# A change to a kernel

A Trainium2 kernel in raw Bass. Each change is traced through the code before it is run; then its result is given, and at the end why.

## The inputs

From the reference program:

~~~python
D_MODEL = 1024
BATCH = 1
SEQ = 256
DEPTH = 2
CHUNK = 64
EPS = 1e-6
PLE_DIM = 256
BRANCH_W = 512
N_BRANCH = 3
GLA_HEADS = 4
GLA_DK = 64
GLA_DV = 128
GLA_RANK = 16
GLA_TAU = 16.0
SB_HEADS = 8
SB_HD = 64
SB_QBLOCK = 128
SWA_QHEADS = 8
SWA_KVHEADS = 2
SWA_GROUP = SWA_QHEADS // SWA_KVHEADS
SWA_HD = 64
SWA_WINDOW = 128
SWA_NCHUNKS = SWA_WINDOW // CHUNK
REL_BUCKETS = 32
REL_MAX_DIST = 128
D_FF = 4 * D_MODEL
IN_SPLITS = (
    GLA_HEADS * GLA_DK,
    GLA_HEADS * GLA_DK,
    GLA_HEADS * GLA_DV,
    GLA_HEADS * GLA_DV,
    GLA_RANK,
    SB_HEADS * SB_HD,
    SB_HEADS * SB_HD,
    SB_HEADS * SB_HD,
    SWA_QHEADS * SWA_HD,
    SWA_KVHEADS * SWA_HD,
    SWA_KVHEADS * SWA_HD,
    N_BRANCH * D_MODEL,
)
IN_WIDTH = sum(IN_SPLITS)
kernel_name = "hybrid_gla_stickbreak_swa_block"
_drawn_inputs = setup_inputs
def setup_inputs(seed: int = 0) -> dict:
    key = jax.random.key(seed)
    ks = jax.random.split(key, 18)
    f32 = jnp.float32
    def nrm(k, shape, scale):
        return jax.random.normal(k, shape, f32) * scale
    return {
        "x": nrm(ks[0], (BATCH, SEQ, D_MODEL), 1.0),
        "p": nrm(ks[1], (DEPTH, BATCH, SEQ, PLE_DIM), 1.0),
        "norm_mix": 1.0 + nrm(ks[2], (DEPTH, D_MODEL), 0.05),
        "w_in": nrm(ks[3], (DEPTH, D_MODEL, IN_WIDTH), D_MODEL ** -0.5),
        "w_a2": nrm(ks[4], (DEPTH, GLA_RANK, GLA_HEADS * GLA_DK), GLA_RANK ** -0.5),
        "b_a": nrm(ks[5], (DEPTH, GLA_HEADS * GLA_DK), 0.1),
        "gla_norm": 1.0 + nrm(ks[6], (DEPTH, GLA_HEADS * GLA_DV), 0.05),
        "sinks": nrm(ks[7], (DEPTH, SWA_QHEADS), 1.0),
        "rel_bias": nrm(ks[8], (REL_BUCKETS, SWA_QHEADS), 0.5),
        "w_branch": nrm(ks[9], (DEPTH, N_BRANCH, BRANCH_W, D_MODEL), BRANCH_W ** -0.5),
        "w_out": nrm(ks[10], (DEPTH, D_MODEL, D_MODEL), D_MODEL ** -0.5),
        "norm_mlp": 1.0 + nrm(ks[11], (DEPTH, D_MODEL), 0.05),
        "w_up": nrm(ks[12], (DEPTH, D_MODEL, D_FF), D_MODEL ** -0.5),
        "w_down": nrm(ks[13], (DEPTH, D_FF, D_MODEL), D_FF ** -0.5),
        "norm_ple": 1.0 + nrm(ks[14], (DEPTH, D_MODEL), 0.05),
        "w_ple": nrm(ks[15], (DEPTH, PLE_DIM, D_MODEL), PLE_DIM ** -0.5),
        "w_ple_gate": nrm(ks[16], (DEPTH, D_MODEL, D_MODEL), D_MODEL ** -0.5),
        "norm_final": 1.0 + nrm(ks[17], (D_MODEL,), 0.05),
    }
def setup_inputs(seed=0):
    import zlib
    import numpy as np
    out = dict(_drawn_inputs(seed))
    spreads = {}
    factors = {'b_a': 3.446, 'gla_norm': 2.852, 'sinks': 8.0, 'norm_ple': 6.916}
    for name, (base, spread) in spreads.items():
        noise = np.random.default_rng([zlib.crc32(name.encode()), seed]).standard_normal(out[name].shape)
        drawn = base * np.exp(spread * noise) if base else spread * noise
        out[name] = __import__('jax').numpy.asarray(drawn.astype(out[name].dtype))
    for name, factor in factors.items():
        out[name] = (out[name] * factor).astype(out[name].dtype)
    return out
~~~

## The kernel

This version passes the check below. Parts that the changes do not touch are left out, as marked.

~~~python
import math
from contextlib import ExitStack
import numpy as np
import concourse.bass as bass
from concourse import mybir
F32 = mybir.dt.float32
F32R = mybir.dt.float32r
I32 = mybir.dt.int32
ALU = mybir.AluOpType
ACT = mybir.ActivationFunctionType
AX = mybir.AxisListType
P = 128
D, S, DEPTH = 1024, 256, 2
DT = D // P
RB = S // P
CHUNK, NC = 64, S // 64
EPS = 1e-6
PLE = 256
BW = 512
BT = BW // P
FF = 4 * D
FT = FF // P
REL_BUCKETS, REL_MAX = 32, 128
SPLITS = dict(qa=256, ka=256, va=512, ra=512, alr=16, qb=512, kb=512, vb=512, qc=512, kc=128, vc=128, gate=3 * D)
# ... lines 25 to 28 left out
IN_WIDTH = _c
RANK = 16
SCALE = 64 ** -0.5
TAU = 16.0
MASKED = -3e38
UNITS = []
UNIT_OF = {}
def _add(name, *units):
    UNIT_OF[name] = len(UNITS)
    UNITS.extend(units)
def _cols(matrix, sub, kt, first, width, step):
    return [(matrix, sub, 0, kt, c, step) for c in range(first, first + width, step)]
# ... lines 41 to 51 left out
_add("ple", ("w_ple", None, 0, PLE // P, 0, D))
_add("pleg", *_cols("w_ple_gate", None, DT, 0, D, 256))
U = len(UNITS)
KIND = [max((n for n in UNIT_OF if UNIT_OF[n] <= u), key=lambda n: UNIT_OF[n]) for u in range(U)]
WITHIN = [u - UNIT_OF[KIND[u]] for u in range(U)]
DOWN_K = FT // DT
ROW_MAJOR = ("va", "vb")
BY_VECTOR = ("qa", "ka", "branch0", "branch1", "branch2", "out", "up", "down", "pleg")
GROUPS = []
for _u in range(U):
    _k = KIND[_u]
    if _k == "ple" or (_k == "down" and WITHIN[_u] % DOWN_K != DOWN_K - 1):
        continue
    _e = "vector" if _k in BY_VECTOR else "scalar"
    if _k.startswith("branch"):
        GROUPS += [(_u, 2 * WITHIN[_u], _e), (_u, 2 * WITHIN[_u] + 1, _e)]
    elif _k == "down":
        GROUPS.append((_u, WITHIN[_u] // DOWN_K, _e))
    else:
        GROUPS.append((_u, WITHIN[_u], _e))
G = len(GROUPS)
ENDS = [1 + KIND[u].startswith("branch") + 3 * (KIND[u] == "ple") for u in range(U)]
DONE = [sum(ENDS[:u + 1]) for u in range(U)]
GROUPS_OF = {u: [g for g in range(G) if GROUPS[g][0] == u] for u in range(U)}
GROUP_DONE = [DONE[GROUPS[g][0]] - (g != GROUPS_OF[GROUPS[g][0]][-1]) for g in range(G)]
ORDINAL = [sum(1 for h in range(g + 1) if GROUPS[h][2] == GROUPS[g][2]) for g in range(G)]
N_FREED = {e: sum(1 for g in GROUPS if g[2] == e) for e in ("scalar", "vector")}
RAW = 3
SPLIT = 3
BANKS = 2
V_BA, V_GLA, V_MLP, V_PLE, V_MIX, V_SINK = 0, 2, 6, 14, 22, 30
NV = 38
TURNED = 30
VECTORS = ((V_BA, 2, "b_a"), (V_GLA, 4, "gla_norm"), (V_MLP, 8, "norm_mlp"), (V_PLE, 8, "norm_ple"), (V_MIX, 8, "norm_mix"))
ROUNDS = 4
TILE = 384
SPLIT_FIRST = [UNIT_OF["out"] + n for n in range(3)] + [10, 11]
WIN_LOGITS = [10, 13, 17, 21]
WIN_TURN = [12, 15, 19, 23]
WIN_OUT = [13, 16, 20, 24]
STICK_LOGITS = [14, 18, 22, 27]
STICK_BETWEEN = [16, 20, 24, 29]
STICK_OUT = [17, 21, 25, 30]
def t5_bucket(rel):
    half = REL_BUCKETS // 2
    exact = half // 2
    ret = half if rel > 0 else 0
    n = abs(rel)
    if n < exact:
        return ret + n
    large = exact + int(np.float32(np.log(np.float32(n) / np.float32(exact)))
                        / np.float32(math.log(REL_MAX / exact)) * np.float32(half - exact))
    return ret + min(large, half - 1)
WIN = 192
RELS = 320
C_ID, C_TRI, C_SB, C_GLA, C_SCAN = 0, 128, 256, 384, 512
C_KEEP = 768
C_WIN, C_HOT = 768, 768 + WIN
C_ALL = C_HOT + RELS
# ... lines 111 to 125 left out
    def __init__(self, sem, per_layer):
        self.sem, self.per_layer = sem, per_layer
    def now(self, i, n):
        return i * self.per_layer + (self.per_layer + n)
    def past(self, i, n):
        return i * self.per_layer + n
def build(nc, A, out):
    with ExitStack() as ctx:
        region = None
        def sb(name, shape, dt=F32, where=None):
            return (where or ctx).enter_context(nc.sbuf_tensor(name, shape, dt))
        def sem(name):
            return ctx.enter_context(nc.semaphore(name))
        pair = [ctx.enter_context(nc.psum_tensor(f"pair{j}", [P, 2, 512], F32)) for j in range(4)]
        M = [pair[b // 2][:, b % 2, :] for b in range(6)]
        ring = [pair[3][:, b, :] for b in range(BANKS)]
# ... lines 142 to 171 left out
        ident = const[:, C_ID:C_ID + P]
# ... lines 173 to 221 left out
        go = h[:, 0:4, :]
# ... lines 223 to 226 left out
        toep_dram = nc.dram_tensor("toeplitz", (8, RELS), F32, kind="Internal").ap()
        load_x = [sem(f"load_x{half}") for half in range(2)]
        load_ident, load_vec, load_rel, load_late, load_fin = (sem("load_" + n) for n in ("ident", "vec", "rel", "late", "fin"))
        setup_pe, setup_act, setup_dve, setup_pool = (sem(n) for n in ("setup_pe", "setup_act", "setup_dve", "setup_pool"))
# ... lines 231 to 252 left out
        sig = {n: Signal(sem(n), c) for n, c in per.items() if c}
        def freed(e, i, g, last_layer=False):
            s = sig["freed_" + GROUPS[g][2]]
            e.wait_ge(s.sem, s.past(i, ORDINAL[g]) if last_layer else s.now(i, ORDINAL[g]))
        def on(e, name, i, n):
            e.wait_ge(sig[name].sem, sig[name].now(i, n))
        def before(e, name, i, n):
            e.wait_ge(sig[name].sem, sig[name].past(i, n))
        def alone(e):
            e.sem_inc(waited, 1)
        def tick(ins, name):
            return ins.then_inc(sig[name].sem, 1)
        block = ctx.enter_context(nc.Block())
        @block.sync
        def _(sp):
# ... lines 268 to 287 left out
            s = sig["products_done"]
            sp.wait_ge(s.sem, s.past(DEPTH, DONE[UNIT_OF["ple"] - 1]))
            sp.dma_start(fin_g[:], A["norm_final"].unsqueeze(0).broadcast_to([P, D])).then_inc(load_fin, 16)
            for n in range(2 * RB):
# ... lines 292 to 297 left out
        def _(pe):
            def three(dst, hi, lo, m_hi, m_lo, start, stop):
                nc.tensor.matmul(dst, hi, m_hi, start=start, stop=False, skip_group_check=True)
                nc.tensor.matmul(dst, hi, m_lo, start=False, stop=False, skip_group_check=True)
                return nc.tensor.matmul(dst, lo, m_hi, start=False, stop=stop, skip_group_check=True)
            def mm(dst, lhsT, rhs, start=True, stop=True):
                return nc.tensor.matmul(dst, lhsT, rhs, start=start, stop=stop, skip_group_check=True)
            pe.wait_ge(load_ident, 16)
# ... lines 306 to 311 left out
            pe.wait_ge(load_vec, 16 * len(VECTORS))
            nc.tensor.transpose(M[4][:, 0:DEPTH * TURNED], vec_rows[:], ident[0:DEPTH * TURNED, 0:DEPTH * TURNED]).then_inc(setup_pe, 1)
            pe.wait_ge(load_rel, 32)
            mm(M[5][0:8, 0:RELS], rel_w[:], set_c[0:REL_BUCKETS, WIN:WIN + RELS]).then_inc(setup_pe, 1)
            with pe.Fori(0, DEPTH) as i:
                def mean_of_squares(n):
                    e = pe
                    if n == 0:
                        before(e, "sq_sum_ready", i, 6)
                        before(e, "squares", i, 12)
                    else:
                        on(e, "sq_sum_ready", i, 2 * n)
                        on(e, "squares", i, 4 * n)
                    for j, t in enumerate((sq_sum[:, 0], sq_sum[:, 1], sq[:, 0], sq[:, 1])):
                        last = mm(M[5][:, 0:S], mean_d[:], t, start=j == 0, stop=j == 3)
                    tick(last, "mean_done")
                def unit(u):
# ... lines 329 to 337 left out
                    elif kind.startswith("branch"):
                        b = int(kind[-1])
                        a_hi, a_lo = o_hi[b], o_lo[b]
                        if n == 0:
                            on(pe, f"o_lo_ready{b}", i, 1 if b == 0 else ROUNDS)
                    elif kind == "down":
                        a_hi, a_lo = u_hi, u_lo
                    elif kind == "ple":
                        a_hi, a_lo = p_hi, p_lo
                        on(pe, "p_hi_ready", i, 1)
                        on(pe, "p_lo_ready", i, 1)
                    groups = GROUPS_OF[u]
                    for j in range(w // 256):
                        if kind == "ple":
                            dst = M[j]
                        else:
                            g = groups[j] if groups else GROUPS_OF[u + DOWN_K - 1 - n % DOWN_K][0]
                            dst = ring[g % BANKS]
                            if kind != "down" or n % DOWN_K == 0:
                                if g >= BANKS:
                                    freed(pe, i, g - BANKS)
                                else:
                                    freed(pe, i, max(v for v in range(G) if v % BANKS == g), last_layer=True)
                        first = kind != "down" or n % DOWN_K == 0
                        end = kind != "down" or n % DOWN_K == DOWN_K - 1
                        for k in range(kt):
                            if j == 0 and n == 0:
                                if k % 2:
                                    pass
                                elif kind == "qa":
                                    before(pe, "x_lo_ready", i, 8 + k // 2 + 1)
                                elif kind in ("up", "pleg"):
                                    on(pe, "x_lo_ready", i, (0 if kind == "up" else 4) + k // 2 + 1)
                                elif kind == "va":
                                    on(pe, "h_lo_ready", i, k // 2 + 1)
                                elif kind == "out":
                                    on(pe, "merged_lo", i, k // 2 + 1)
                            if kind == "down" and n < DOWN_K and k % 2 == 0:
                                on(pe, "u_lo_ready", i, (n * DT + k) // 2 + 1)
                            for m in range(2):
                                st = first and k == 0 and m == 0
                                sp_ = end and k == kt - 1
                                if kind in ROW_MAJOR:
                                    break
                                c = j * 256 + m * P
                                last = three(dst[:, m * S:(m + 1) * S], hi[:, k, c:c + P], lo[:, k, c:c + P],
                                             a_hi[:, k0 + k, :], a_lo[:, k0 + k, :], st, sp_)
                            if kind in ROW_MAJOR:
                                for b in range(RB):
                                    last = three(dst[:, b * S:(b + 1) * S],
                                                 a_hi[:, k, b * P:(b + 1) * P], a_lo[:, k, b * P:(b + 1) * P],
                                                 hi[:, k, :], lo[:, k, :], k == 0 and b == 0, k == kt - 1)
                        if j < w // 256 - 1:
                            tick(last, "products_done")
                    tick(last, "products_done")
                for u in range(U):
                    if u == 1:
                        mean_of_squares(0)
                        on(pe, "alr_weights_ready", i, 1)
                        for k in range(DT):
                            last = mm(M[0][0:RANK, 0:S], w_alr[:, k, :], x[:, k, :], k == 0, k == DT - 1)
                        tick(last, "alr_done")
                    if u == UNIT_OF["up"] + 1:
                        mean_of_squares(1)
                    if u == UNIT_OF["pleg"] + 1:
                        mean_of_squares(2)
                    if u == 2:
                        on(pe, "alr_ready", i, 1)
                        for t in range(2):
                            last = mm(M[1][:, t * S:(t + 1) * S], w_a2[:, t * P:(t + 1) * P], alr[:])
                        tick(last, "decay_done")
                    if u == 5:
                        on(pe, "gla_dve", i, 8)
                        for b in range(RB):
                            for t in range(2):
                                last = nc.tensor.transpose(M[0][:, (b * 2 + t) * P:(b * 2 + t + 1) * P], k_a[:, t, b * P:(b + 1) * P], ident)
                        tick(last, "kend_turned")
                        for e in range(2):
                            for t in range(2):
                                for b in range(RB):
                                    r = slice(64 * e, 64 * e + 64)
                                    last = mm(M[2 + e][:, (t * 2 + b) * P:(t * 2 + b + 1) * P], k_dec[r, t, b * P:(b + 1) * P], q_a[r, t, b * P:(b + 1) * P])
                        tick(last, "scores_done")
                    if u == 6:
# ... lines 422 to 424 left out
                        for c in range(3):
                            r = slice(64 * (c % 2), 64 * (c % 2) + 64)
                            for t in range(2):
                                for e in range(2):
                                    at = ((c // 2) * 2 + t) * P
                                    last = mm(M[4 + c % 2][64 * e:64 * e + 64, at:at + P], k_row[r, c // 2, t, 64 * e:64 * e + 64],
                                              v_a[r, c // 2, (2 * t + e) * P:(2 * t + e + 1) * P])
                        tick(last, "dstate_done")
                    if u == 8:
                        on(pe, "gla_dve", i, 15)
                        for e in range(2):
                            for t in range(2):
                                hd = 2 * t + e
                                for b in range(RB):
                                    dst = M[2 + e]
                                    at = t * S + b * P
                                    mm(dst[:, at:at + P], v_a[:, b, hd * P:(hd + 1) * P], a_t[:, e, t, b, :], True, False)
                                    for c in range(max(2 * b, 1), 2 * b + 2):
                                        r = slice(64 * e, 64 * e + 64)
                                        last = mm(dst[:, t * S + c * CHUNK:t * S + (c + 1) * CHUNK], state[r, c - 1, t, :],
                                                  q_a[r, t, c * CHUNK:(c + 1) * CHUNK], False, c == 2 * b + 1)
                        tick(last, "gla_out_done")
# ... lines 447 to 546 left out
        def split_of(u):
            return (False, DONE[u - SPLIT]) if u >= SPLIT else (True, DONE[max(v for v in range(U) if v % SPLIT == u)])
        @block.scalar
        def _(act):
            copy = nc.scalar.activation
            act.dma_start(ident, A["constants"][:, C_ID:C_ID + P]).then_inc(load_ident, 16)
            for c0, n, name in VECTORS:
                act.dma_start(vec_rows[DEPTH * c0:DEPTH * (c0 + n), :], A[name].rearrange("l (a p) -> (l a) p", p=P)).then_inc(load_vec, 16)
            act.preload_act_table_set("natural_log_exp_and_others")
            def square(j, last_sum):
                if j >= 2:
                    act.wait_ge(sig["sq_sum_ready"].sem, last_sum)
                tick(copy(sq_sum if j == 0 else sq, x[:, 2 * j:2 * j + 2, :], ACT.Square), "squares")
            def high_of_x(j, m):
                dst, g = ((h_hi, vec[:, V_MLP:V_MLP + DT]), (h_hi, vec[:, V_PLE:V_PLE + DT]), (m_hi, g_next[:]))[m]
                for k in (2 * j, 2 * j + 1):
                    last = copy(dst[:, k, :], x[:, k, :], ACT.Copy, scale=g[:, k:k + 1])
                tick(last, "x_hi_ready")
# ... lines 565 to 568 left out
            act.wait_ge(setup_pe, 4 + 1)
            copy(vecs[:, 0:DEPTH * TURNED], M[4][:, 0:DEPTH * TURNED], ACT.Copy).then_inc(setup_act, 1)
            act.wait_ge(setup_dve, 2)
            for j in range(4):
                high_of_x(j, 2)
            square(2, sig["sq_sum_ready"].now(-1, 4 + 1))
            with act.Fori(0, DEPTH) as i:
                def split(u):
                    past, n = split_of(u)
                    s = sig["products_done"]
                    act.wait_ge(s.sem, s.past(i, n) if past else s.now(i, n))
                    r = landed[u % RAW]
                    act.wait_ge(r.sem, r.now(i, 16 * (u // RAW + 1)))
                    tick(copy(w_hi[u % SPLIT][:], raw[u % RAW][:], ACT.Copy), "hi_ready")
                def norm(n):
                    on(act, "var_ready", i, n + 1)
                    tick(copy(n_y[:], n_v[:], ACT.Ln), "root_started")
                    on(act, "root_started", i, 2 * n + 1)
                    tick(copy(n_y[:], n_y[:], ACT.Exp, scale=-0.5), "root_started")
                def high_of_h():
                    for j in range(4):
                        on(act, "h_ready", i, 2 * j + 2)
                        tick(copy(h_hi[:, 2 * j:2 * j + 2, :], h[:, 2 * j:2 * j + 2, :], ACT.Copy), "h_hi_ready")
                def empty_late(g):
                    u, n, engine = GROUPS[g]
                    kind = KIND[u]
                    f = sig["freed_vector"]
                    if kind == "branch2":
                        on(act, "merged", i, 5 + n)
                        tick(copy(m_hi[:, 2 * n:2 * n + 2, :], h[:, 2 * n:2 * n + 2, :], ACT.Copy), "merged_hi")
                    if kind == "up":
                        act.wait_ge(f.sem, f.now(i, ORDINAL[g]))
                        if n:
                            on(act, "u_lo_ready", i, n)
                        tick(copy(u_sq[:], relu[:, n % 2, :], ACT.Square), "u_sq_ready")
                        tick(copy(u_hi[:, 2 * n:2 * n + 2, :], relu[:, n % 2, :], ACT.Square), "u_hi_ready")
                    m = {"out": 0, "down": 1, "pleg": 2}.get(KIND[u])
                    if m is not None and not (m == 2 and n == 3):
                        square(n, sig["sq_sum_ready"].now(i, 2 * m + n - 1))
                def empty(g):
                    u, n, engine = GROUPS[g]
                    kind = KIND[u]
                    src = ring[g % BANKS]
                    two = src.rearrange("p (k n) -> p k n", k=2)
                    if engine == "vector":
                        f = sig["freed_vector"]
                        if kind in ("out", "down"):
                            act.wait_ge(f.sem, f.now(i, ORDINAL[g]))
                            high_of_x(n, 0 if kind == "out" else 1)
                        if kind == "pleg":
                            act.wait_ge(f.sem, f.now(i, ORDINAL[g]))
                            buf = q_b[:, 2 * (n % 2):2 * (n % 2) + 2, :]
                            tick(copy(buf, buf, ACT.Sigmoid), "ple_gate_ready")
                            on(act, "x_ready", i, n + 1)
                            high_of_x(n, 2)
                        return
                    on(act, "products_done", i, GROUP_DONE[g])
                    if kind == "kcvc":
                        for kv in range(2):
                            for half in range(2):
                                copy(k_c[64 * half:64 * half + 64, kv, :], src[64 * kv:64 * kv + 64, 0:S], ACT.Copy)
                        last = copy(v_c_t, src[:, S:2 * S], ACT.Copy)
                    else:
                        if kind.startswith("gate"):
                            b = int(kind[-1])
                            if b:
                                on(act, "freed_vector", i, ORDINAL[GROUPS_OF[UNIT_OF[f"branch{b - 1}"] + n // 2][n % 2]])
                            else:
                                on(act, "o_hi_ready0", i, 1)
                        dst = {"qa": lambda: q_a[:], "ka": lambda: k_a[:], "qb": lambda: q_b[:, 2 * n:2 * n + 2, :],
                               "kb": lambda: k_b[:, 2 * n:2 * n + 2, :], "qc": lambda: q_c[:, 2 * n:2 * n + 2, :],
                               "ra": lambda: r_t[:, 2 * n:2 * n + 2, :], "va": lambda: v_a[:, :, 256 * n:256 * n + 256],
                               "vb": lambda: v_b[:, :, 256 * n:256 * n + 256]}.get(kind, lambda: gate[:, 2 * n:2 * n + 2, :])()
                        last = copy(dst, two, ACT.Copy)
                    tick(last, "freed_scalar")
                split(0)
                split(1)
                square(3, sig["sq_sum_ready"].past(i, 6))
                act.preload_act_table_set("natural_log_exp_and_others")
                for u in range(U + 1):
                    if u == 1:
                        norm(0)
                        high_of_h()
                    if u == UNIT_OF["up"] + 1:
                        norm(1)
                    if u == UNIT_OF["pleg"] + 1:
                        split(u + 2)
                        norm(2)
                    if u and u - 1 in SPLIT_FIRST:
                        split(u + 2)
                    if u:
                        for g in GROUPS_OF[u - 1]:
                            empty(g)
                    branch_start = KIND[min(u, U - 1)].startswith("branch") and WITHIN[min(u, U - 1)] == 0
                    early = u in WIN_LOGITS or branch_start or u - 1 in SPLIT_FIRST
                    if u + 2 < U and early and u - 1 not in SPLIT_FIRST:
                        split(u + 2)
                    if u == UNIT_OF["ple"]:
                        for j in range(4):
                            on(act, "products_done", i, DONE[u] - 3 + j)
                            tick(copy(gate[:, 2 * j:2 * j + 2, :], M[j].rearrange("p (k n) -> p k n", k=2), ACT.Copy), "ple_ready")
                    if u == 2:
                        on(act, "decay_done", i, 1)
                        on(act, "vec_ready", i, 1)
                        for t in range(2):
                            tick(copy(ga[:, t, :], M[1][:, t * S:(t + 1) * S], ACT.Identity, bias=vec[:, V_BA + t:V_BA + t + 1]), "gla_act")
                        on(act, "gla_dve", i, 1)
# ... lines 676 to 685 left out
                    if u == 5:
                        on(act, "kend_turned", i, 1)
                        tick(copy(work[:, 1536:2048], M[0], ACT.Copy), "gla_act")
                    if u == 7:
                        on(act, "freed_scalar", i, ORDINAL[GROUPS_OF[UNIT_OF["ra"] + 1][0]])
                        tick(copy(r_t, r_t, ACT.Silu), "silu_ready")
                        act.preload_act_table_set("natural_log_exp_and_others")
                    if u == 8:
                        on(act, "gla_out_done", i, 1)
                        for e in range(2):
                            tick(copy(go[:, e::2, :], M[2 + e].rearrange("p (k n) -> p k n", k=2), ACT.Copy), "gla_act")
                        for e in range(2):
                            tick(copy(gc[:, e::2, :], M[2 + e].rearrange("p (k n) -> p k n", k=2), ACT.Square), "gla_act")
                    if u == 10:
                        on(act, "v_c_turned", i, 1)
                        tick(copy(v_c[:], M[2][:, 0:S].rearrange("p (b n) -> p b n", b=RB), ACT.Copy), "v_c_ready")
                        on(act, "gla_dve", i, 17)
                        tick(copy(gy, gc, ACT.Ln), "gla_act")
                        on(act, "gla_act", i, 14)
                        tick(copy(gy, gy, ACT.Exp, scale=-0.5), "gla_act")
                    if u == 12:
                        on(act, "gla_dve", i, 25)
                        tick(copy(o_hi[0], go, ACT.Copy), "o_hi_ready0")
                    if u in WIN_OUT:
                        t = WIN_OUT.index(u)
                        on(act, "win_out_done", i, t + 1)
                        tick(copy(o_hi[1][:, t, :], M[4][:, 0:S], ACT.Copy), "o_hi_ready1")
                    if u in WIN_TURN:
                        t = WIN_TURN.index(u)
                        on(act, "win_turned", i, t + 1)
                        tick(copy(win_t[:].rearrange("p e k n -> p e (k n)"), pair[0][:, :, 0:TILE], ACT.Copy), "win_act")
                    if u in WIN_LOGITS:
                        t = WIN_LOGITS.index(u)
                        on(act, "win_dve", i, 15 * t + 9)
                        for e in range(2):
# ... lines 721 to 725 left out
                    if u in STICK_OUT:
                        t = STICK_OUT.index(u)
                        on(act, "stick_out_done", i, t + 1)
                        tick(copy(o_hi[2][:, t, :], M[5][:, 0:S], ACT.Copy), "o_hi_ready2")
                    if u in STICK_LOGITS:
                        t = STICK_LOGITS.index(u)
                        on(act, "stick_logits_done", i, t + 1)
                        if t == 0:
                            on(act, "gla_dve", i, 24)
                        tick(copy(sz, pair[1][:, :, 0:TILE], ACT.Copy, scale=SCALE), "stick_act")
                        on(act, "stick_dve", i, 4 * t + 1)
                        tick(copy(sl, sl, ACT.Exp), "stick_act")
                        on(act, "stick_act", i, 4 * t + 2)
                        tick(copy(sl, sl, ACT.Ln, bias=1.0), "stick_act")
                    if u in STICK_BETWEEN:
                        t = STICK_BETWEEN.index(u)
                        on(act, "stick_dve", i, 4 * t + 4)
                        tick(copy(sl, sbeta, ACT.Exp), "stick_act")
                    if branch_start:
                        b = int(KIND[u][-1])
                        on(act, "freed_scalar", i, ORDINAL[GROUPS_OF[u - 1][0]])
                        tick(copy(gate[:], gate[:], ACT.Sigmoid), "gate_ready")
                        act.preload_act_table_set("natural_log_exp_and_others")
                    if u == UNIT_OF["out"]:
                        on(act, "p_turned", i, 1)
                        tick(copy(p_hi[:], M[0].rearrange("p (k n) -> p k n", k=2), ACT.Copy), "p_hi_ready")
                    if u + 2 < U and not early and u != UNIT_OF["pleg"] + 1:
                        split(u + 2)
                    if u:
                        for g in GROUPS_OF[u - 1]:
                            empty_late(g)
            square(3, sig["sq_sum_ready"].past(DEPTH, 6))
            act.preload_act_table_set("natural_log_exp_and_others")
            act.wait_ge(fin["dve"], 1)
            copy(y_row[:, 1, :], y_row[:, 0, :], ACT.Ln).then_inc(fin["act"], 1)
            act.wait_ge(fin["act"], 1)
            copy(y_row[:, 1, :], y_row[:, 1, :], ACT.Exp, scale=-0.5).then_inc(fin["act"], 1)
        @block.vector
        def _(dve):
            tt, ts, stt = nc.vector.tensor_tensor, nc.vector.tensor_scalar, nc.vector.scalar_tensor_tensor
            nc.vector.memset(mean_d[:], 1.0 / D)
            nc.vector.memset(mean_v[:], 1.0 / P)
            nc.vector.memset(ones[:], 1.0).then_inc(setup_dve, 1)
            nc.vector.memset(vecs[:, DEPTH * TURNED:], 1.0)
            def low_of_x(j, m):
                hi, lo, g = ((h_hi, h_lo, vec[:, V_MLP:V_MLP + DT]), (h_hi, h_lo, vec[:, V_PLE:V_PLE + DT]), (m_hi, m_lo, g_next[:]))[m]
                for k in (2 * j, 2 * j + 1):
                    last = stt(lo[:, k, :], x[:, k, :], g[:, k:k + 1], hi[:, k, :].bitcast(F32), ALU.mult, ALU.subtract)
                tick(last, "x_lo_ready")
# ... lines 775 to 781 left out
            for j in range(4):
                dve.wait_ge(sig["x_hi_ready"].sem, sig["x_hi_ready"].now(-1, 8 + j + 1))
                low_of_x(j, 2)
            with dve.Fori(0, DEPTH) as i:
                def split(u):
                    on(dve, "hi_ready", i, u + 1)
                    tick(tt(w_lo[u % SPLIT][:], raw[u % RAW][:], w_hi[u % SPLIT][:].bitcast(F32), ALU.subtract), "lo_ready")
                def norm(n):
                    on(dve, "mean_done", i, n + 1)
                    tick(ts(n_v[:], M[5][:, 0:S], EPS, None, ALU.add), "var_ready")
                    on(dve, "root_started", i, 2 * n + 2)
                    tick(stt(n_t[:], n_y[:], -0.5, n_v[:], ALU.mult, ALU.mult), "root_step")
                    on(dve, "root_step", i, 3 * n + 1)
                    tick(tt(n_t[:], n_t[:], n_y[:], ALU.mult), "root_step")
                    on(dve, "root_step", i, 3 * n + 2)
                    tick(stt(n_y[:], n_t[:], 1.5, n_y[:], ALU.add, ALU.mult), "root_step")
                    on(dve, "root_step", i, 3 * n + 3)
                def low_of_h(j):
                    two = slice(2 * j, 2 * j + 2)
                    on(dve, "h_hi_ready", i, j + 1)
                    tick(tt(h_lo[:, two, :], h[:, two, :], h_hi[:, two, :].bitcast(F32), ALU.subtract), "h_lo_ready")
                def empty(g):
                    u, n, engine = GROUPS[g]
                    kind = KIND[u]
                    src = ring[g % BANKS].rearrange("p (k n) -> p k n", k=2)
                    two = slice(2 * n, 2 * n + 2)
                    if engine == "scalar":
                        return
                    on(dve, "products_done", i, GROUP_DONE[g])
                    y2 = n_y[:].unsqueeze(1).broadcast_to([P, 2, S])
                    if kind in ("qa", "ka"):
                        tick(tt((q_a if kind == "qa" else k_a)[:], src, y2, ALU.mult), "freed_vector")
                        return
                    if kind == "up":
                        if n >= 2:
                            on(dve, "u_hi_ready", i, n - 1)
                        tick(stt(relu[:, n % 2, :].rearrange("p (k n) -> p k n", k=2), src, 0.0, y2, ALU.max, ALU.mult), "freed_vector")
                        return
                    if kind == "pleg":
                        buf = q_b[:, 2 * (n % 2):2 * (n % 2) + 2, :]
                        if n >= 2:
                            on(dve, "x_ready", i, n - 1)
                        tick(tt(buf, src, y2, ALU.mult), "freed_vector")
                        on(dve, "ple_gate_ready", i, n + 1)
                        on(dve, "ple_ready", i, n + 1)
                        tick(tt(buf, buf, gate[:, two, :], ALU.mult), "ple_mul")
                        on(dve, "ple_mul", i, n + 1)
                        tick(tt(x[:, two, :], x[:, two, :], buf, ALU.add), "x_ready")
                        on(dve, "x_hi_ready", i, 8 + n + 1)
                        low_of_x(n, 2)
                        return
                    if kind in ("out", "down"):
                        m = 0 if kind == "out" else 1
                        tick(tt(x[:, two, :], x[:, two, :], src, ALU.add), "freed_vector")
                        if u not in SPLIT_FIRST:
                            on(dve, "x_hi_ready", i, 4 * m + n + 1)
                            low_of_x(n, m)
                        return
                    b = int(kind[-1])
                    on(dve, "gate_ready", i, b + 1)
                    if b == 0:
                        tick(tt(h[:, two, :], gate[:, two, :], src, ALU.mult), "freed_vector")
                        return
                    if 4 * (b - 1) + n:
                        on(dve, "merged", i, 4 * (b - 1) + n)
                    tick(tt(gated[:].rearrange("p (k n) -> p k n", k=2), gate[:, two, :], src, ALU.mult), "freed_vector")
                    on(dve, "freed_vector", i, ORDINAL[g])
                    tick(tt(h[:, two, :], h[:, two, :], gated[:].rearrange("p (k n) -> p k n", k=2), ALU.add), "merged")
                    if b == 2 and n % 2:
                        for n in (n - 1, n):
                            two = slice(2 * n, 2 * n + 2)
                            on(dve, "merged_hi", i, n + 1)
                            tick(tt(m_lo[:, two, :], h[:, two, :], m_hi[:, two, :].bitcast(F32), ALU.subtract), "merged_lo")
                def low_of_up(n):
                    on(dve, "u_hi_ready", i, n + 1)
                    two = slice(2 * n, 2 * n + 2)
                    tick(tt(u_lo[:, two, :], u_sq[:].rearrange("p (k n) -> p k n", k=2), u_hi[:, two, :].bitcast(F32), ALU.subtract), "u_lo_ready")
                split(0)
                for c0, n, _ in VECTORS:
                    nc.vector.tensor_copy(vec[:, c0:c0 + n], vecs[:, bass.ds(i * n + DEPTH * c0, n)])
                dve.wait_ge(load_late, 16 * 3)
                nc.vector.tensor_copy(vec[:, V_SINK:], sinks[:, bass.ds(i, 1), :].rearrange("p a v -> p (a v)"))
                before(dve, "x_lo_ready", i, 12)
                tick(nc.vector.tensor_copy(g_next[:], vecs[:, bass.ds(i * DT + (DEPTH * V_MIX + DT), DT)]), "vec_ready")
                split(1)
                for u in range(U + 1):
                    if u == 0:
                        dve.wait_ge(small_landed.sem, small_landed.now(i, 32))
                        on(dve, "vec_ready", i, 1)
                        tick(tt(w_alr[:], w_alr[:], vec[:, V_MIX:V_MIX + DT].unsqueeze(2).broadcast_to([P, DT, RANK]), ALU.mult), "alr_weights_ready")
                    if u == 1:
                        norm(0)
                        on(dve, "alr_done", i, 1)
                        tick(tt(alr[:], M[0][0:RANK, 0:S], n_y[0:RANK, :], ALU.mult), "alr_ready")
                    if u == UNIT_OF["up"] + 1:
                        norm(1)
                    if u == UNIT_OF["pleg"] + 1:
                        split(u + 2)
                        norm(2)
                    if u:
                        for g in GROUPS_OF[u - 1]:
                            empty(g)
                    if u and u - 1 in SPLIT_FIRST:
                        split(u + 2)
                        if KIND[u - 1] == "out":
                            on(dve, "x_hi_ready", i, WITHIN[u - 1] + 1)
                            low_of_x(WITHIN[u - 1], 0)
                    if u == 1:
                        for k in range(DT):
                            tick(stt(h[:, k, :], x[:, k, :], vec[:, V_MIX + k:V_MIX + k + 1], n_y[:], ALU.mult, ALU.mult), "h_ready")
                            if k >= 3 and k % 2:
                                low_of_h((k - 3) // 2)
                        low_of_h(3)
# ... lines 895 to 901 left out
                            tick(nc.vector.tensor_tensor_scan(gb[:, t, :], scan_keep, ga[:, t, :], 0.0, ALU.mult, ALU.add), "gla_dve")
# ... lines 903 to 914 left out
                    if u == 4:
                        on(dve, "freed_scalar", i, ORDINAL[GROUPS_OF[UNIT_OF["va"] + 1][0]])
                        v_h = v_a.rearrange("p b (h n) -> p b h n", h=4)
                        tick(nc.vector.tensor_reduce(v_sum[:], v_h, AX.X, ALU.add), "v_centred")
# ... lines 919 to 930 left out
                        tick(nc.vector.tensor_copy(state[:, 0], M[4][:, 0:2 * P].rearrange("p (t n) -> p t n", t=2)), "gla_dve")
# ... lines 932 to 936 left out
                    if u == 10:
                        on(dve, "gla_var_done", i, 1)
                        for j in range(2):
                            tick(ts(gc[:, 2 * j:2 * j + 2, :], M[4 + j].rearrange("p (k n) -> p k n", k=2), EPS, None, ALU.add), "gla_dve")
                    if u == 11:
                        on(dve, "gla_act", i, 15)
                        on(dve, "gla_dve", i, 17)
                        tick(stt(gt, gy, -0.5, gc, ALU.mult, ALU.mult), "gla_dve")
                        on(dve, "gla_dve", i, 18)
                        tick(tt(gt, gt, gy, ALU.mult), "gla_dve")
                        on(dve, "gla_dve", i, 19)
                        tick(stt(gy, gt, 1.5, gy, ALU.add, ALU.mult), "gla_dve")
                        on(dve, "gla_dve", i, 20)
                        for a in range(4):
                            tick(stt(go[:, a, :], go[:, a, :], vec[:, V_GLA + a:V_GLA + a + 1], gy[:, a, :], ALU.mult, ALU.mult), "gla_dve")
                        on(dve, "gla_dve", i, 24)
                        on(dve, "silu_ready", i, 1)
                        tick(tt(go, go, r_t, ALU.mult), "gla_dve")
                    if u == 12:
                        on(dve, "o_hi_ready0", i, 1)
                        tick(tt(o_lo[0], go, o_hi[0].bitcast(F32), ALU.subtract), "o_lo_ready0")
                    if u in WIN_OUT:
                        t = WIN_OUT.index(u)
                        on(dve, "o_hi_ready1", i, t + 1)
                        tick(tt(o_lo[1][:, t, :], M[4][:, 0:S], o_hi[1][:, t, :].bitcast(F32), ALU.subtract), "o_lo_ready1")
                    if u in WIN_LOGITS:
                        t = WIN_LOGITS.index(u)
                        n0 = 15 * t
                        on(dve, "win_logits_done", i, t + 1)
                        on(dve, "zeroed", i, 1)
                        if t == 0:
# ... lines 968 to 972 left out
                        on(dve, "win_dve", i, n0 + 4)
                        tick(nc.vector.tensor_reduce(stat[:, 0, 0::2], win_p[:, :, 0:P], AX.X, ALU.max), "win_dve")
                        tick(nc.vector.tensor_reduce(stat[:, 0, 1::2], win_p[:, :, TILE - WIN:TILE], AX.X, ALU.max), "win_dve")
                        on(dve, "win_dve", i, n0 + 6)
                        by_head = lambda k: stat[:, k, :].rearrange("p (e b) -> p e b", e=2)
                        sink = vec[:, V_SINK + 2 * t:V_SINK + 2 * t + 2].unsqueeze(2).broadcast_to([P, 2, 2])
                        tick(tt(by_head(0), by_head(0), sink, ALU.max), "win_dve")
                        on(dve, "win_dve", i, n0 + 7)
                        tick(ts(stat[:, 1, :], stat[:, 0, :], -1.0, None, ALU.mult), "win_dve")
# ... lines 982 to 992 left out
                    if u in STICK_OUT:
                        t = STICK_OUT.index(u)
                        on(dve, "o_hi_ready2", i, t + 1)
                        tick(tt(o_lo[2][:, t, :], M[5][:, 0:S], o_hi[2][:, t, :].bitcast(F32), ALU.subtract), "o_lo_ready2")
                    if u in STICK_LOGITS:
                        t = STICK_LOGITS.index(u)
                        on(dve, "stick_act", i, 4 * t + 1)
                        tick(stt(sl, sz, -1.0, sz, ALU.mult, ALU.min), "stick_dve")
                        on(dve, "stick_act", i, 4 * t + 3)
                        tick(stt(sbeta, sz, 0.0, sl, ALU.min, ALU.subtract), "stick_dve")
                        on(dve, "stick_dve", i, 4 * t + 2)
                        tick(tt(sz, sbeta, sz, ALU.subtract), "stick_dve")
                    if u in STICK_BETWEEN:
                        t = STICK_BETWEEN.index(u)
                        on(dve, "stick_between_done", i, t + 1)
                        tick(tt(sbeta, sbeta, pair[1][:, :, 0:TILE], ALU.add), "stick_dve")
                    if u == UNIT_OF["out"]:
                        on(dve, "p_hi_ready", i, 1)
                        tick(tt(p_lo[:], M[0].rearrange("p (k n) -> p k n", k=2), p_hi[:].bitcast(F32), ALU.subtract), "p_lo_ready")
                    if u + 2 < U and u != UNIT_OF["pleg"] + 1 and u - 1 not in SPLIT_FIRST:
                        split(u + 2)
                    if u and KIND[u - 1] == "up":
                        low_of_up(WITHIN[u - 1])
            dve.wait_ge(fin["pe"], 2)
            for b in range(RB):
                last = ts(y_row[:, 0, b:b + 1], M[5 - b][:, 0:1], EPS, None, ALU.add)
            last.then_inc(fin["dve"], 1)
            dve.wait_ge(fin["act"], 2)
            stt(y_row[:, 2, :], y_row[:, 1, :], -0.5, y_row[:, 0, :], ALU.mult, ALU.mult).then_inc(fin["dve"], 1)
            dve.wait_ge(fin["dve"], 2)
            tt(y_row[:, 2, :], y_row[:, 2, :], y_row[:, 1, :], ALU.mult).then_inc(fin["dve"], 1)
            dve.wait_ge(fin["dve"], 3)
# ... lines 1025 to 1032 left out
        def _(pool):
            tt = nc.gpsimd.tensor_tensor
            def add_squares(j, n_squares):
                pool.wait_ge(sig["squares"].sem, n_squares)
                tick(tt(sq_sum, sq_sum, sq, ALU.add), "sq_sum_ready")
# ... lines 1038 to 1042 left out
            for name, s in sorted(sig.items(), key=lambda item: item[0] != "lo_ready"):
                given = {"squares": 3 + 1, "sq_sum_ready": 2, "x_ready": 4, "x_hi_ready": 4, "x_lo_ready": 4}.get(name, 0)
                if s.per_layer > given:
                    pool.sem_inc(s.sem, s.per_layer - given)
# ... lines 1047 to 1057 left out
            with pool.Fori(0, DEPTH) as i:
                before(pool, "products_done", i, DONE[UNIT_OF["ple"] - 1])
                alone(pool)
                nc.gpsimd.memset(a_t[:], 0.0)
# ... lines 1062 to 1072 left out
_INS = ["x", "p", "norm_mix", "w_in", "w_a2", "b_a", "gla_norm", "sinks", "rel_bias", "w_branch", "w_out",
        "norm_mlp", "w_up", "w_down", "norm_ple", "w_ple", "w_ple_gate", "norm_final"]
def kernel(**inputs):
# ... lines 1076 to 1083 left out
    for n, a in given.items():
        arrays["in_" + n] = a
        aps[n] = nc.dram_tensor("in_" + n, a.shape, mybir.dt.from_np(a.dtype), kind="ExternalInput").ap()
    out = nc.dram_tensor("out", (S, D), F32, kind="ExternalOutput").ap()
# ... lines 1088 to 1091 left out
~~~

## The check

Each version is built for the chip and then run in the instruction-level simulator with its race detector on. The run must end, and the outputs must be finite and agree with the reference within bounds. A version can fail by a data race, a semaphore race, a deadlock, NaN or inf, wrong values, a read of memory that it has not written, or a refusal by the build. The simulator fills memory that was never written with NaN and refuses most reads of bytes that still belong to an earlier tile. The race detector takes semaphore waits and drains, with what follows from them, as order. Queue order serves between TensorE's matmuls and transposes, except in the row-tile case below; on another engine it does not order a compute instruction's write after an earlier compute instruction's read, whatever the distance. It also counts as data races, when nothing orders them, two engines on one PSUM bank and 32-partition quadrant, reads included; two matmuls from different row tiles of one tiling mode into one bank and quadrant; and two Pool instructions in which different Q7 cores both read or both write the same 16 partitions, the cores being counted from each operand's start partition. A wait on an engine's compute instruction covers its earlier compute instructions. Most reads of SBUF or PSUM bytes last written under another tensor's name are refused, padding included.

## Change 1, to the kernel above

~~~diff
--- before.py
+++ after.py
@@ -76,6 +76,7 @@
 GROUP_DONE = [DONE[GROUPS[g][0]] - (g != GROUPS_OF[GROUPS[g][0]][-1]) for g in range(G)]
 ORDINAL = [sum(1 for h in range(g + 1) if GROUPS[h][2] == GROUPS[g][2]) for g in range(G)]
 N_FREED = {e: sum(1 for g in GROUPS if g[2] == e) for e in ("scalar", "vector")}
+WARM = 28
 RAW = 3
 SPLIT = 3
 BANKS = 2
@@ -390,6 +391,9 @@
                         if j < w // 256 - 1:
                             tick(last, "products_done")
                     tick(last, "products_done")
+                freed(pe, i, max(g for g in range(G) if g % BANKS == 0), last_layer=True)
+                for _ in range(WARM):
+                    mm(ring[0][:, 0:P], ident, ident)
                 for u in range(U):
                     if u == 1:
                         mean_of_squares(0)
@@ -660,6 +664,9 @@
                         for g in GROUPS_OF[u - 1]:
                             empty(g)
                     branch_start = KIND[min(u, U - 1)].startswith("branch") and WITHIN[min(u, U - 1)] == 0
+                    if u == UNIT_OF["out"]:
+                        for g in GROUPS_OF[u - 1]:
+                            empty_late(g)
                     early = u in WIN_LOGITS or branch_start or u - 1 in SPLIT_FIRST
                     if u + 2 < U and early and u - 1 not in SPLIT_FIRST:
                         split(u + 2)
@@ -703,9 +710,6 @@
                         tick(copy(gy, gc, ACT.Ln), "gla_act")
                         on(act, "gla_act", i, 14)
                         tick(copy(gy, gy, ACT.Exp, scale=-0.5), "gla_act")
-                    if u == 12:
-                        on(act, "gla_dve", i, 25)
-                        tick(copy(o_hi[0], go, ACT.Copy), "o_hi_ready0")
                     if u in WIN_OUT:
                         t = WIN_OUT.index(u)
                         on(act, "win_out_done", i, t + 1)
@@ -741,6 +745,9 @@
                         t = STICK_BETWEEN.index(u)
                         on(act, "stick_dve", i, 4 * t + 4)
                         tick(copy(sl, sbeta, ACT.Exp), "stick_act")
+                    if u == 13:
+                        on(act, "gla_dve", i, 25)
+                        tick(copy(o_hi[0], go, ACT.Copy), "o_hi_ready0")
                     if branch_start:
                         b = int(KIND[u][-1])
                         on(act, "freed_scalar", i, ORDINAL[GROUPS_OF[u - 1][0]])
@@ -751,7 +758,7 @@
                         tick(copy(p_hi[:], M[0].rearrange("p (k n) -> p k n", k=2), ACT.Copy), "p_hi_ready")
                     if u + 2 < U and not early and u != UNIT_OF["pleg"] + 1:
                         split(u + 2)
-                    if u:
+                    if u and u != UNIT_OF["out"]:
                         for g in GROUPS_OF[u - 1]:
                             empty_late(g)
             square(3, sig["sq_sum_ready"].past(DEPTH, 6))
@@ -822,13 +829,17 @@
                         if n >= 2:
                             on(dve, "x_ready", i, n - 1)
                         tick(tt(buf, src, y2, ALU.mult), "freed_vector")
+                        if n:
+                            on(dve, "x_hi_ready", i, 8 + n)
+                            low_of_x(n - 1, 2)
                         on(dve, "ple_gate_ready", i, n + 1)
                         on(dve, "ple_ready", i, n + 1)
                         tick(tt(buf, buf, gate[:, two, :], ALU.mult), "ple_mul")
                         on(dve, "ple_mul", i, n + 1)
                         tick(tt(x[:, two, :], x[:, two, :], buf, ALU.add), "x_ready")
-                        on(dve, "x_hi_ready", i, 8 + n + 1)
-                        low_of_x(n, 2)
+                        if n == 3:
+                            on(dve, "x_hi_ready", i, 8 + 4)
+                            low_of_x(3, 2)
                         return
                     if kind in ("out", "down"):
                         m = 0 if kind == "out" else 1
@@ -857,13 +868,13 @@
                     two = slice(2 * n, 2 * n + 2)
                     tick(tt(u_lo[:, two, :], u_sq[:].rearrange("p (k n) -> p k n", k=2), u_hi[:, two, :].bitcast(F32), ALU.subtract), "u_lo_ready")
                 split(0)
+                split(1)
                 for c0, n, _ in VECTORS:
                     nc.vector.tensor_copy(vec[:, c0:c0 + n], vecs[:, bass.ds(i * n + DEPTH * c0, n)])
                 dve.wait_ge(load_late, 16 * 3)
                 nc.vector.tensor_copy(vec[:, V_SINK:], sinks[:, bass.ds(i, 1), :].rearrange("p a v -> p (a v)"))
                 before(dve, "x_lo_ready", i, 12)
                 tick(nc.vector.tensor_copy(g_next[:], vecs[:, bass.ds(i * DT + (DEPTH * V_MIX + DT), DT)]), "vec_ready")
-                split(1)
                 for u in range(U + 1):
                     if u == 0:
                         dve.wait_ge(small_landed.sem, small_landed.now(i, 32))
@@ -946,13 +957,14 @@
                         tick(tt(gt, gt, gy, ALU.mult), "gla_dve")
                         on(dve, "gla_dve", i, 19)
                         tick(stt(gy, gt, 1.5, gy, ALU.add, ALU.mult), "gla_dve")
+                    if u == 12:
                         on(dve, "gla_dve", i, 20)
                         for a in range(4):
                             tick(stt(go[:, a, :], go[:, a, :], vec[:, V_GLA + a:V_GLA + a + 1], gy[:, a, :], ALU.mult, ALU.mult), "gla_dve")
                         on(dve, "gla_dve", i, 24)
                         on(dve, "silu_ready", i, 1)
                         tick(tt(go, go, r_t, ALU.mult), "gla_dve")
-                    if u == 12:
+                    if u == 14:
                         on(dve, "o_hi_ready0", i, 1)
                         tick(tt(o_lo[0], go, o_hi[0].bitcast(F32), ALU.subtract), "o_lo_ready0")
                     if u in WIN_OUT:
@@ -1009,7 +1021,9 @@
                     if u == UNIT_OF["out"]:
                         on(dve, "p_hi_ready", i, 1)
                         tick(tt(p_lo[:], M[0].rearrange("p (k n) -> p k n", k=2), p_hi[:].bitcast(F32), ALU.subtract), "p_lo_ready")
-                    if u + 2 < U and u != UNIT_OF["pleg"] + 1 and u - 1 not in SPLIT_FIRST:
+                    if u == UNIT_OF["out"]:
+                        split(u + 1)
+                    if u + 2 < U and u != UNIT_OF["pleg"] + 1 and u - 1 not in SPLIT_FIRST and u != UNIT_OF["out"] - 1:
                         split(u + 2)
                     if u and KIND[u - 1] == "up":
                         low_of_up(WITHIN[u - 1])
~~~

### Trace

1. The hunks, in order.
- `WARM = 28`: a constant.
- TensorE, top of each layer: a `freed(..., last_layer=True)` wait, then 28 matmuls `ident`×`ident` into `ring[0][:, 0:P]` (`pair[3]`, first bank).
- ScalarE, at `u == out`: `empty_late` of the last branch2 unit moves before the split. It touches `merged`, `m_hi`, `merged_hi`.
- ScalarE: the copy `go`→`o_hi[0]` moves from u=12 to late in u=13 (`gla_dve` 25, `o_hi_ready0`).
- ScalarE: the late `empty_late` is skipped at `u == out`.
- VectorE pleg: `low_of_x(n-1, 2)` is deferred one group, and `low_of_x(3, 2)` comes at the end.
- VectorE: `split(1)` moves ahead of the `vec` copies.
- VectorE: the `go` scaling (`gla_dve` 21 to 25) moves from 11 to 12, and `o_lo[0]` from 12 to 14.
- VectorE: `split(out+1)` moves from u=out-1 to the end of u=out.

2. Unit numbers. The `_add` lines are left out. From `SPLITS` at 256 columns a unit, qa, ka, va×2, ra×2, qc×2, kcvc, qb×2, kb×2, vb×2 make 15 units. No gate unit therefore needs to come before about 15, but the exact order is not printed.

3. Warm-up matmuls. Do they collide with a reader of `ring[0]`?
- The wait is the same expression that `unit(0)` uses for g=0: `freed(pe, i, max(v ... v % BANKS == g), last_layer=True)`.
- The last groups are pleg, freed by `tick(tt(buf, src, y2), "freed_vector")`, the only read of `src`.
- Layer 0: `past(0, ORDINAL)` is at most `per_layer`, which Pool pre-increments. Before that, the printed set-up writes only `M[4]` and `M[5]`, not `pair[3]`.
- `ident` is covered by `pe.wait_ge(load_ident, 16)`. It is a slice of `const` and already the identity operand of the transposes, 128×128 into 128 fp32 columns.
- A reader of `ring[1]` is on another bank.
- Written-bits: group 0 begins with `start=True` at k=0, m=0. The Trainium skill, PSUM — Partial Sum Buffer, states that this clears the bits of the whole bank on the written quadrants. Columns 0:256 are overwritten and m=1 finds clear bits. The same page has matmuls completing in program order, and all are full-array tiles.
- No tick is added, so `DONE` is unchanged. The warm-up leaves nothing behind.

4. ScalarE `empty_late` at out, o = `UNIT_OF["out"]`. Branch units hold two groups each (`2 * WITHIN`, `+1`), so unit o-1 has n=2,3 and waits `merged` 7 and 8.
- Old order at u=o: `p_hi` copy, `split(o+2)`, `empty_late`. New order: `empty_late`, `p_hi`, `split(o+2)`.
- VectorE at u=o runs `empty` for n=2,3. It needs `products_done` of unit o-1, `gate_ready` 3 and its own `merged` ticks. After that it waits `merged_hi` 3 and 4.
- ScalarE supplied the high halves of unit o-1 and `gate_ready` in earlier trips, so 7 and 8 arrive. Tick order on `merged_hi` is still 1..4.
- The squares in `empty_late` do not apply to branch2, and nothing else moves with it.

5. Deferred VectorE `split(o+1)`. Is each split issued once and in order?
- u=o-2 issues `split(o)`, u=o-1 now issues none, and u=o issues `split(o+1)` then `split(o+2)` (o-1 is not in `SPLIT_FIRST`).
- u=o+1 issues `split(o+3)` through the `SPLIT_FIRST` branch. `lo_ready` counts stay monotone.
- `split(o+1)` waits `hi_ready` o+2, ticked at ScalarE u=o-1 after `products_done` of unit o-2, which also frees the `w_lo` slot.
- It now stands behind `p_hi_ready`, which needs `p_turned`; that TensorE line is left out. The printed `split(o+2)` already stood behind the same wait.
- For a cycle, the turn would have to follow unit o+1 on TensorE. ScalarE waits for `p_turned` at u=o, before `split(o+2)`, so a turn after o+1 is possible in principle. Its place cannot be read from the printed lines.
- ScalarE `split(o+2)` writes `w_hi[(o+2)%3]`, not the slot `(o+1)%3` that the deferred subtraction reads.
- The refill of `raw[(o+1)%3]` is in the sync block, left out.

6. pleg, run by hand, with `x_lo_ready` counted 9 to 12.
- n=0: mult, add, `x_ready` 1, no low.
- n=1: `on x_hi_ready 9`, which ScalarE ticks after `x_ready` 1, then `low_of_x(0, 2)`, tick 9.
- n=2: wait 10, tick 10. n=3: wait 11, tick 11; then add, wait 12, tick 12. Four ticks, as before.
- `low_of_x(n-1)` reads `x[:, 2n-2:2n]`. The wait on `x_hi_ready` follows from the `x_ready` tick of the add that wrote it. The later add writes `x[:, 2n:2n+2]`, which is disjoint.
- ScalarE's sigmoid for n waits only on `freed_vector`, ticked before the new wait, so no cycle forms.
- `g_next` is rewritten after `before(dve, "x_lo_ready", i, 12)`, still the last tick.

7. `split(1)` earlier. It waits `hi_ready` 2. ScalarE's `split(0)`, `split(1)` open its loop and need only `products_done` of the past layer and the landing semaphore. The `vec` copies now stand after one more wait, which only adds order.

8. `go` scaling at u=12 on VectorE.
- Ticks 18 to 20 stay at u=11 and 21 to 25 come at u=12. No other `gla_dve` tick is printed between them.
- Between them fall `split(13)` (late at u=11), `empty` of unit 11 and `split(14)` (11 is in `SPLIT_FIRST`). `split(14)` waits `hi_ready` 15, from ScalarE's first act at u=12, which needs `DONE[11]`.
- ScalarE at u=12 no longer waits on `gla_dve`. Its first waits on it are 25 at u=13 and 24 at u=14.
- Could VectorE u=12 wait on ScalarE u=13? It waits on `hi_ready` 15 and `silu_ready` (u=7) only, so it cannot.

9. `o_hi[0]` at the end of ScalarE u=13.
- Before it come `WIN_OUT` t=0 and `WIN_LOGITS` t=1, which waits `win_dve` 24 from VectorE u=13. That block needs `o_hi_ready1` 1, ticked earlier by ScalarE, and nothing from `o_hi_ready0`.
- VectorE waits `o_hi_ready0` at u=14, after ScalarE's tick. gate0 waits `o_hi_ready0` 1 on ScalarE itself. This would hang if a gate0 group were emptied at u≤13, that is gate0 at unit 12 or earlier. The count in step 2 allows 15; the list is left out.

10. Do longer lifetimes of `gy`, `r_t`, `go`, `o_hi[0]` meet an aliased writer?
- `go = h[:, 0:4, :]` is next written by branch0's `tt(h...)` on VectorE. That waits on `products_done`, behind TensorE's `o_lo_ready0` wait, which orders it after the read at u=14.
- Stick writes to `sz`, `sl` at ScalarE u=14 stand behind `gla_dve` 24 (the last read of `gy`), and now also behind 25 from u=13.
- VectorE's window writes at u=13 follow the `gy` reads at u=12. Previously the `o_hi_ready0` wait at u=12 gave this order; that wait is now at 14. VectorE's own `on(dve, "gla_dve", i, 24)` covers the `gy` reads, but not tick 25, which reads `r_t`; ahead of the `win_p` writes at u=13 VectorE waits on ScalarE through `o_hi_ready1`. That tick came after ScalarE's wait on 25 in the old code and comes before it now.
- A race of the `win_p` writes there needs `win_p` to share bytes with `r_t` or `go`. `win_p` is written at u=10 while `r_t` is live until 11 in the old code, and `go` is live too, so they are distinct bytes.
- Whether ScalarE's outputs at u=12 and 13 (units 11 and 12) alias `r_t` is in the layout lines, left out.

11. Weighing. No fault follows from the printed lines. The open points are an alias in the omitted layout (step 10, a possible data race) and the place of `p_turned` and gate0 (steps 5 and 9, a possible deadlock). The riskiest new access is the warm-up write into `ring[0]`. It is closed by the `freed(..., last_layer=True)` wait before it and by `start=True` in group 0 after it. The forecast is a pass.

Verdict before the run: it passes the check (chance of passing: 70 in 100).

### Result

The version passed the check.

## Why change 1 passed

A near version failed with a data race:

~~~text
PsumBankConflict: PSUM bank conflict (core 0): Activation READ(pair2) and the earlier PE WRITE(pair2) both use PSUM bank 4, partitions 0-31, and nothing orders them: the earlier instruction is PE instruction #27 and engine Activation is only synchronized with PE instructions through #17.
Prior Instruction I-769 :  PE Matmult out=[dt.float32@pair2_set+384:[[1024, 128], [1, 128]]] in=[dt.float32@const_set:[[768, 128], [1, 128]], dt.float32@const_set:[[768, 128], [1, 128]]] start_tensor_calc=True stop_tensor_calc=True tile_size=(128, 128) tile_position=(0, 0) 
[cut]
~~~

From that version to this one:

~~~diff
--- before.py
+++ after.py
@@ -392,6 +392,7 @@
                             tick(last, "products_done")
                     tick(last, "products_done")
+                freed(pe, i, max(g for g in range(G) if g % BANKS == 0), last_layer=True)
                 for _ in range(WARM):
-                    mm(M[4][:, 3 * P:], ident, ident)
+                    mm(ring[0][:, 0:P], ident, ident)
                 for u in range(U):
                     if u == 1:
~~~

The riskiest new access is the 28 warm-up matmuls, which TensorE issues at the top of each layer with no tick of their own. The rule comes from the check, and the Trainium skill, PSUM — Partial Sum Buffer, states it too: two engines on one bank and 32-partition quadrant need an order, even on disjoint columns.

The near version wrote `M[4][:, 3 * P:]`. `M[4]` is `pair[2][:, 0, :]`, which matches the message's `pair2`, offset 384 and bank 4. In layer 0 ScalarE reads that bank, likely in the set-up line `copy(vecs[:, 0:DEPTH * TURNED], M[4][:, 0:DEPTH * TURNED], ACT.Copy)`, columns 0 to 59. Its only printed wait on TensorE is `setup_pe` 5, which fits "synchronized with PE instructions through #17", while the write is #27. No printed TensorE wait ahead of the warm-up covers that copy.

The passing version keeps that copy but aims the warm-up at `ring[0]`, in `pair[3]`, which no printed set-up line touches. From layer 1 on, the last reader of `ring[0]` is the previous layer's pleg evacuation, and `freed(pe, i, max(g for g in range(G) if g % BANKS == 0), last_layer=True)` waits for it. Dropping that wait alone was not run. Group 0's `start=True` then clears the bank's written-bits, so the warm-up products are overwritten.

On a chip. No chip run of this version is shown, and a pass in the simulator leaves that open.

The trace in hindsight. Step 3 decided it: it tied the `freed` wait to the last pleg read, found no printed set-up access to `pair[3]`, and closed the written-bits. Step 8 is false in "Its first waits on it are 25 at u=13 and 24 at u=14": ScalarE already waits on `gla_dve` 1 at u=2 and 17 at u=10. The conclusion for u=12 stands. Step 8 also misplaces `split(13)`: 10 is in `SPLIT_FIRST`, so VectorE issues it early at u=11, before ticks 18 to 20, and skips the late split. Step 5 is false in "a turn after o+1 is possible in principle": in the passing kernel before the change, ScalarE ticks `merged_hi` 3 and 4 only after its wait on `p_turned`, and unit o waits for `merged_lo` 4, so the turn cannot follow unit o on TensorE.

Steps 2, 5, 9 and 10 rested on left-out lines, and step 2's unit order was a guess. The pass settles, for the simulator, the deadlock doubts over `p_turned` and gate0 and the alias doubt over `r_t`.

To carry over. When dummy matmuls are added to warm TensorE, list every ScalarE or VectorE access to the target PSUM bank, including set-up code before the loop and the previous layer's last reader. Each needs a semaphore order, since unused columns of the same bank and quadrant do not protect.
